# Expert array order: primaries first and overflow arrays last, with the next layer's modulation units moved to the last 24 arrays

A Trainium2 kernel in raw Bass, reviewed for correctness before it was run.

## The reference

~~~python
import jax
import jax.numpy as jnp
from jax import lax
import numpy as np
D_MODEL = 1024
BATCH = 1
SEQ = 128
DEPTH = 2
DEC_BATCH = 1
DEC_SEQ = 128
PAST_LEN = 128
GRID_W = 64
N_EVEN = (DEPTH + 1) // 2
N_ODD = DEPTH // 2
MIX_HALF = D_MODEL // 2
RET_HEADS = 4
RET_DV = MIX_HALF // RET_HEADS
RET_DK = RET_DV // 2
RET_CHUNK = 128
NA_HEADS = 4
NA_DH = MIX_HALF // NA_HEADS
NA_WIN_R = 8
NA_WIN_C = 16
CONV_CH = MIX_HALF
ATT_HEADS = 4
ATT_KV_HEADS = 2
ATT_DH = MIX_HALF // ATT_HEADS
ROPE_THETA = 10000.0
Q_BLOCK = 128
N_EXPERTS = 64
EXPERT_HIDDEN = D_MODEL // 8
SHARED_HIDDEN = EXPERT_HIDDEN
TOP_K = 8
N_GROUPS = 8
TOPK_GROUPS = 4
ROUTED_SCALE = 2.5
DEEPNORM_ALPHA = (2 * DEPTH) ** 0.25
DEEPNORM_BETA = (8 * DEPTH) ** -0.25
LN_EPS = 1e-5
RMS_EPS = 1e-6
EVEN_SIZES = (RET_HEADS * RET_DK, RET_HEADS * RET_DK, RET_HEADS * RET_DV, RET_HEADS * RET_DV,
              NA_HEADS * NA_DH, NA_HEADS * NA_DH, NA_HEADS * NA_DH)
ODD_SIZES = (CONV_CH, CONV_CH, CONV_CH, ATT_HEADS * ATT_DH, ATT_KV_HEADS * ATT_DH, ATT_KV_HEADS * ATT_DH)
IN_EVEN = sum(EVEN_SIZES)
IN_ODD = sum(ODD_SIZES)
MIX_EVEN = RET_HEADS * RET_DV + NA_HEADS * NA_DH
MIX_ODD = CONV_CH + ATT_HEADS * ATT_DH
kernel_name = 'hybrid_prefix_diffusion_trunk_step'
def _split(p, sizes):
    out, s = [], 0
    for n in sizes:
        out.append(p[..., s:s + n])
        s += n
    return out
def layer_norm(x, g, b):
    xf = x.astype(jnp.float32)
    mu = xf.mean(-1, keepdims=True)
    var = jnp.square(xf - mu).mean(-1, keepdims=True)
    return ((xf - mu) * lax.rsqrt(var + LN_EPS) * g + b).astype(x.dtype)
def rms_norm(x, g):
    xf = x.astype(jnp.float32)
    return (xf * lax.rsqrt(jnp.square(xf).mean(-1, keepdims=True) + RMS_EPS) * g).astype(x.dtype)
def head_norm(x):
    xf = x.astype(jnp.float32)
    mu = xf.mean(-1, keepdims=True)
    var = jnp.square(xf - mu).mean(-1, keepdims=True)
    return (xf - mu) * lax.rsqrt(var + LN_EPS)
def adaln(cond, w_mod, b_mod):
    m = jax.nn.silu(cond) @ w_mod + b_mod
    return jnp.split(m, 6, axis=-1)
def modulate(x, shift, scale):
    return x * (1.0 + scale) + shift
def post_norm(x, y, gate, g, b):
    return layer_norm(DEEPNORM_ALPHA * x + (1.0 + gate) * y, g, b)
def attend_blocked(q, k, v):
    B, Lq, Hq, dh = q.shape
    hkv = k.shape[2]
    g = Hq // hkv
    nb = Lq // Q_BLOCK
    scale = dh ** -0.5
    qb = q.reshape(B, nb, Q_BLOCK, hkv, g, dh).transpose(1, 0, 2, 3, 4, 5)
    def blk(qi):
        s = jnp.einsum('bqkgd,blkd->bkgql', qi, k) * scale
        p = jax.nn.softmax(s.astype(jnp.float32), axis=-1).astype(v.dtype)
        return jnp.einsum('bkgql,blkd->bqkgd', p, v)
    o = lax.map(blk, qb)
    return o.transpose(1, 0, 2, 3, 4, 5).reshape(B, Lq, Hq * dh)
def axial_rope(x):
    B, N, H, dh = x.shape
    t = jnp.arange(N)
    row = (t // GRID_W).astype(jnp.float32)
    col = (t % GRID_W).astype(jnp.float32)
    n_freq = dh // 4
    freqs = ROPE_THETA ** (-jnp.arange(n_freq, dtype=jnp.float32) / n_freq)
    ang = jnp.concatenate([row[:, None] * freqs, col[:, None] * freqs], axis=-1)
    cos = jnp.cos(ang)[None, :, None, :]
    sin = jnp.sin(ang)[None, :, None, :]
    x1 = x[..., 0::2].astype(jnp.float32)
    x2 = x[..., 1::2].astype(jnp.float32)
    out = jnp.stack([x1 * cos - x2 * sin, x1 * sin + x2 * cos], axis=-1).reshape(x.shape)
    return out.astype(x.dtype)
def retention_scan(q, k, v, log_gamma, s0):
    q, k, v, s0 = (t.astype(jnp.float32) for t in (q, k, v, s0))
    B, H, L, _ = q.shape
    C = RET_CHUNK
    n = L // C
    def chunks(t):
        return t.reshape(B, H, n, C, t.shape[-1]).transpose(2, 0, 1, 3, 4)
    pos = jnp.arange(C, dtype=jnp.float32)
    lg = log_gamma.astype(jnp.float32)[:, None]
    rel = pos[:, None] - pos[None, :]
    intra = jnp.where(rel >= 0, jnp.exp(lg[..., None] * jnp.maximum(rel, 0.0)), 0.0)
    q_decay = jnp.exp(lg * (pos + 1.0))
    k_decay = jnp.exp(lg * (C - 1.0 - pos))
    chunk_decay = jnp.exp(lg[:, 0] * C)
    def step(s, qkv):
        qc, kc, vc = qkv
        att = jnp.einsum('bhid,bhjd->bhij', qc, kc) * intra
        o = jnp.einsum('bhij,bhjv->bhiv', att, vc) + jnp.einsum('bhid,bhdv->bhiv', qc * q_decay[..., None], s)
        s = s * chunk_decay[:, None, None] + jnp.einsum('bhjd,bhjv->bhdv', kc * k_decay[..., None], vc)
        return s, o
    s, o = lax.scan(step, s0, (chunks(q), chunks(k), chunks(v)))
    o = o.transpose(1, 2, 0, 3, 4).reshape(B, H, L, -1)
    return o, s
def retention_branch(q, k, v, g, decay_logit, s0):
    B, L = q.shape[:2]
    log_gamma = jax.nn.log_sigmoid(decay_logit.astype(jnp.float32))
    qt, kt, vt = (t.transpose(0, 2, 1, 3) for t in (q, k, v))
    o_f, s_f = retention_scan(qt, kt, vt, log_gamma[0], s0[:, 0])
    o_b, s_b = retention_scan(jnp.flip(qt, 2), jnp.flip(kt, 2), jnp.flip(vt, 2), log_gamma[1], s0[:, 1])
    o = (o_f + jnp.flip(o_b, 2)).transpose(0, 2, 1, 3)
    out = (head_norm(o).reshape(B, L, -1) * jax.nn.silu(g.astype(jnp.float32))).astype(g.dtype)
    return out, jnp.stack([s_f, s_b], axis=1)
def na_latent(q, k, v, kc, vc, rpb):
    B, N, H, dh = q.shape
    rows = N // GRID_W
    wr = min(NA_WIN_R, rows)
    wc = NA_WIN_C
    nk = wr * GRID_W
    qg = q.reshape(B, rows, GRID_W, H, dh)
    kg = k.reshape(B, rows, GRID_W, H, dh)
    vg = v.reshape(B, rows, GRID_W, H, dh)
    col = jnp.arange(GRID_W)
    col_start = jnp.clip(col - wc // 2, 0, GRID_W - wc)
    col_in = (col[None, :] >= col_start[:, None]) & (col[None, :] < col_start[:, None] + wc)
    col_off = jnp.clip(col[None, :] - col[:, None] + NA_WIN_C - 1, 0, 2 * NA_WIN_C - 2)
    band_mask = jnp.broadcast_to(col_in[:, None, :], (GRID_W, wr, GRID_W)).reshape(GRID_W, nk)
    scale = dh ** -0.5
    def one_row(r):
        rs = jnp.clip(r - wr // 2, 0, rows - wr)
        qr = lax.dynamic_index_in_dim(qg, r, axis=1, keepdims=False)
        kb = lax.dynamic_slice_in_dim(kg, rs, wr, axis=1).reshape(B, nk, H, dh)
        vb = lax.dynamic_slice_in_dim(vg, rs, wr, axis=1).reshape(B, nk, H, dh)
        row_off = rs + jnp.arange(wr) - r + NA_WIN_R - 1
        bias = rpb[:, row_off[None, :, None], col_off[:, None, :]].reshape(H, GRID_W, nk)
        s_band = jnp.einsum('bqhd,bkhd->bhqk', qr, kb) * scale + bias
        s_band = jnp.where(band_mask, s_band, -jnp.inf)
        s_ctx = jnp.einsum('bqhd,blhd->bhql', qr, kc) * scale
        s = jnp.concatenate([s_band.astype(jnp.float32), s_ctx.astype(jnp.float32)], axis=-1)
        p = jax.nn.softmax(s, axis=-1).astype(v.dtype)
        return (jnp.einsum('bhqk,bkhd->bqhd', p[..., :nk], vb)
                + jnp.einsum('bhql,blhd->bqhd', p[..., nk:], vc))
    out = lax.map(one_row, jnp.arange(rows))
    return out.transpose(1, 0, 2, 3, 4).reshape(B, N, H * dh)
def even_project(h, w_in):
    B, L, _ = h.shape
    qr, kr, vr, gr, qn, kn, vn = _split(h @ w_in, EVEN_SIZES)
    qr = qr.reshape(B, L, RET_HEADS, RET_DK)
    kr = kr.reshape(B, L, RET_HEADS, RET_DK) * (RET_DK ** -0.5)
    vr = vr.reshape(B, L, RET_HEADS, RET_DV)
    qn, kn, vn = (t.reshape(B, L, NA_HEADS, NA_DH) for t in (qn, kn, vn))
    return qr, kr, vr, gr, qn, kn, vn
def even_mixer_ctx(h, w_in, w_out, decay_logit):
    qr, kr, vr, gr, qn, kn, vn = even_project(h, w_in)
    s0 = jnp.zeros((h.shape[0], 2, RET_HEADS, RET_DK, RET_DV), jnp.float32)
    ret, state = retention_branch(qr, kr, vr, gr, decay_logit, s0)
    na = attend_blocked(qn, kn, vn)
    out = jnp.concatenate([ret, na.astype(ret.dtype)], axis=-1) @ w_out
    return out, state, kn, vn
def even_mixer_lat(h, w_in, w_out, decay_logit, rpb, state, kc, vc):
    qr, kr, vr, gr, qn, kn, vn = even_project(h, w_in)
    ret, _ = retention_branch(qr, kr, vr, gr, decay_logit, state)
    na = na_latent(qn, kn, vn, kc, vc, rpb)
    return jnp.concatenate([ret, na.astype(ret.dtype)], axis=-1) @ w_out
def short_conv(u, w):
    up = jnp.pad(u, ((0, 0), (1, 1), (0, 0)))
    return up[:, :-2] * w[0] + up[:, 1:-1] * w[1] + up[:, 2:] * w[2]
def odd_project(h, w_in, conv_w, qn_g, kn_g):
    B, L, _ = h.shape
    b_g, c_g, u, q, k, v = _split(h @ w_in, ODD_SIZES)
    conv = b_g * short_conv(c_g * u, conv_w)
    q = rms_norm(q.reshape(B, L, ATT_HEADS, ATT_DH), qn_g)
    k = rms_norm(k.reshape(B, L, ATT_KV_HEADS, ATT_DH), kn_g)
    v = v.reshape(B, L, ATT_KV_HEADS, ATT_DH)
    return conv, q, k, v
def odd_mixer_ctx(h, w_in, w_out, conv_w, qn_g, kn_g):
    conv, q, k, v = odd_project(h, w_in, conv_w, qn_g, kn_g)
    att = attend_blocked(q, k, v)
    out = jnp.concatenate([conv, att.astype(conv.dtype)], axis=-1) @ w_out
    return out, k, v
def odd_mixer_lat(h, w_in, w_out, conv_w, qn_g, kn_g, kc, vc):
    conv, q, k, v = odd_project(h, w_in, conv_w, qn_g, kn_g)
    q = axial_rope(q)
    k = axial_rope(k)
    keys = jnp.concatenate([k, kc.astype(k.dtype)], axis=1)
    vals = jnp.concatenate([v, vc.astype(v.dtype)], axis=1)
    att = attend_blocked(q, keys, vals)
    return jnp.concatenate([conv, att.astype(conv.dtype)], axis=-1) @ w_out
def moe_ffn(h, router_w, router_b, wg, wu, wd, sg, su, sd):
    shp = h.shape
    x = h.reshape(-1, shp[-1])
    T = x.shape[0]
    scores = jax.nn.sigmoid((x @ router_w).astype(jnp.float32))
    sel = scores + router_b.astype(jnp.float32)
    grp_score = lax.top_k(sel.reshape(T, N_GROUPS, -1), 2)[0].sum(-1)
    _, gidx = lax.top_k(grp_score, TOPK_GROUPS)
    gmask = jax.nn.one_hot(gidx, N_GROUPS).sum(1) > 0
    emask = jnp.repeat(gmask, N_EXPERTS // N_GROUPS, axis=1)
    _, eidx = lax.top_k(jnp.where(emask, sel, -jnp.inf), TOP_K)
    w = jnp.take_along_axis(scores, eidx, axis=-1)
    w = w / w.sum(-1, keepdims=True) * ROUTED_SCALE
    gate = jnp.einsum('tk,tke->te', w, jax.nn.one_hot(eidx, N_EXPERTS, dtype=jnp.float32)).astype(x.dtype)
    hg = jnp.einsum('td,edf->tef', x, wg)
    hu = jnp.einsum('td,edf->tef', x, wu)
    y = jnp.einsum('tef,efd->td', jax.nn.silu(hg) * hu * gate[:, :, None], wd)
    y = y + (jax.nn.silu(x @ sg) * (x @ su)) @ sd
    return y.reshape(shp)
def setup_inputs(seed: int = 0) -> dict:
    key = jax.random.key(seed)
    ks = jax.random.split(key, 30)
    def nrm(k, shape, scale):
        return jax.random.normal(k, shape, jnp.float32) * scale
    gam = 1.0 - 2.0 ** (-5.0 - jnp.arange(RET_HEADS, dtype=jnp.float32))
    base_logit = jnp.log(gam) - jnp.log1p(-gam)
    return {
        'x_prompt': nrm(ks[0], (BATCH, SEQ, D_MODEL), 1.0),
        'x_sample': nrm(ks[1], (DEC_BATCH, DEC_SEQ, D_MODEL), 1.0),
        'c': nrm(ks[2], (DEC_BATCH, D_MODEL), 1.0),
        'state_ret': nrm(ks[3], (DEC_BATCH, N_EVEN, 2, RET_HEADS, RET_DK, RET_DV), 1.0),
        'cache_na_k': nrm(ks[4], (DEC_BATCH, N_EVEN, PAST_LEN, NA_HEADS, NA_DH), 1.0),
        'cache_na_v': nrm(ks[5], (DEC_BATCH, N_EVEN, PAST_LEN, NA_HEADS, NA_DH), 1.0),
        'cache_att_k': nrm(ks[6], (DEC_BATCH, N_ODD, PAST_LEN, ATT_KV_HEADS, ATT_DH), 1.0),
        'cache_att_v': nrm(ks[7], (DEC_BATCH, N_ODD, PAST_LEN, ATT_KV_HEADS, ATT_DH), 1.0),
        'c_ctx': nrm(ks[8], (D_MODEL,), 1.0),
        'w_mod': nrm(ks[9], (DEPTH, D_MODEL, 6 * D_MODEL), 0.2 * D_MODEL ** -0.5),
        'b_mod': nrm(ks[10], (DEPTH, 6 * D_MODEL), 0.01),
        'ln_g': 1.0 + nrm(ks[11], (DEPTH, 2, D_MODEL), 0.02),
        'ln_b': nrm(ks[12], (DEPTH, 2, D_MODEL), 0.02),
        'w_in_even': nrm(ks[13], (N_EVEN, D_MODEL, IN_EVEN), D_MODEL ** -0.5),
        'w_out_even': nrm(ks[14], (N_EVEN, MIX_EVEN, D_MODEL), DEEPNORM_BETA * MIX_EVEN ** -0.5),
        'ret_decay_logit': jnp.broadcast_to(base_logit, (N_EVEN, 2, RET_HEADS)) + nrm(ks[15], (N_EVEN, 2, RET_HEADS), 0.05),
        'na_rpb': nrm(ks[16], (N_EVEN, NA_HEADS, 2 * NA_WIN_R - 1, 2 * NA_WIN_C - 1), 0.1),
        'w_in_odd': nrm(ks[17], (N_ODD, D_MODEL, IN_ODD), D_MODEL ** -0.5),
        'w_out_odd': nrm(ks[18], (N_ODD, MIX_ODD, D_MODEL), DEEPNORM_BETA * MIX_ODD ** -0.5),
        'conv_w': nrm(ks[19], (N_ODD, 3, CONV_CH), 3.0 ** -0.5),
        'q_norm_g': 1.0 + nrm(ks[20], (N_ODD, ATT_DH), 0.02),
        'k_norm_g': 1.0 + nrm(ks[21], (N_ODD, ATT_DH), 0.02),
        'router_w': nrm(ks[22], (DEPTH, D_MODEL, N_EXPERTS), D_MODEL ** -0.5),
        'router_b': nrm(ks[23], (DEPTH, N_EXPERTS), 0.01),
        'exp_w_gate': nrm(ks[24], (DEPTH, N_EXPERTS, D_MODEL, EXPERT_HIDDEN), D_MODEL ** -0.5),
        'exp_w_up': nrm(ks[25], (DEPTH, N_EXPERTS, D_MODEL, EXPERT_HIDDEN), D_MODEL ** -0.5),
        'exp_w_down': nrm(ks[26], (DEPTH, N_EXPERTS, EXPERT_HIDDEN, D_MODEL), DEEPNORM_BETA * EXPERT_HIDDEN ** -0.5),
        'sh_w_gate': nrm(ks[27], (DEPTH, D_MODEL, SHARED_HIDDEN), D_MODEL ** -0.5),
        'sh_w_up': nrm(ks[28], (DEPTH, D_MODEL, SHARED_HIDDEN), D_MODEL ** -0.5),
        'sh_w_down': nrm(ks[29], (DEPTH, SHARED_HIDDEN, D_MODEL), DEEPNORM_BETA * SHARED_HIDDEN ** -0.5),
    }
def reference(x_prompt, x_sample, c, state_ret, cache_na_k, cache_na_v, cache_att_k, cache_att_v, c_ctx,
              w_mod, b_mod, ln_g, ln_b, w_in_even, w_out_even, ret_decay_logit, na_rpb,
              w_in_odd, w_out_odd, conv_w, q_norm_g, k_norm_g, router_w, router_b,
              exp_w_gate, exp_w_up, exp_w_down, sh_w_gate, sh_w_up, sh_w_down):
    ctx_cond = c_ctx[None, None, :]
    lat_cond = c[:, None, :]
    yp, ys = x_prompt, x_sample
    ret_states, na_k, na_v, att_k, att_v = [], [], [], [], []
    for l in range(DEPTH):
        i = l // 2
        mp = adaln(ctx_cond, w_mod[l], b_mod[l])
        ms = adaln(lat_cond, w_mod[l], b_mod[l])
        hp = modulate(yp, mp[0], mp[1])
        hs = modulate(ys, ms[0], ms[1])
        if l % 2 == 0:
            op, st, kp, vp = even_mixer_ctx(hp, w_in_even[i], w_out_even[i], ret_decay_logit[i])
            os_ = even_mixer_lat(hs, w_in_even[i], w_out_even[i], ret_decay_logit[i], na_rpb[i],
                                 state_ret[:, i], cache_na_k[:, i], cache_na_v[:, i])
            ret_states.append(st)
            na_k.append(kp)
            na_v.append(vp)
        else:
            op, kp, vp = odd_mixer_ctx(hp, w_in_odd[i], w_out_odd[i], conv_w[i], q_norm_g[i], k_norm_g[i])
            os_ = odd_mixer_lat(hs, w_in_odd[i], w_out_odd[i], conv_w[i], q_norm_g[i], k_norm_g[i],
                                cache_att_k[:, i], cache_att_v[:, i])
            att_k.append(kp)
            att_v.append(vp)
        yp = post_norm(yp, op, mp[2], ln_g[l, 0], ln_b[l, 0])
        ys = post_norm(ys, os_, ms[2], ln_g[l, 0], ln_b[l, 0])
        moe_w = (router_w[l], router_b[l], exp_w_gate[l], exp_w_up[l], exp_w_down[l], sh_w_gate[l], sh_w_up[l], sh_w_down[l])
        yp = post_norm(yp, moe_ffn(modulate(yp, mp[3], mp[4]), *moe_w), mp[5], ln_g[l, 1], ln_b[l, 1])
        ys = post_norm(ys, moe_ffn(modulate(ys, ms[3], ms[4]), *moe_w), ms[5], ln_g[l, 1], ln_b[l, 1])
    new_state_ret = jnp.stack(ret_states, axis=1)
    new_na_k = jnp.stack(na_k, axis=1)
    new_na_v = jnp.stack(na_v, axis=1)
    new_att_k = jnp.stack(att_k, axis=1)
    new_att_v = jnp.stack(att_v, axis=1)
    return (yp, ys, new_state_ret, new_na_k, new_na_v, new_att_k, new_att_v)
_drawn_inputs = setup_inputs
def setup_inputs(seed=0):
    import zlib
    import numpy as np
    out = dict(_drawn_inputs(seed))
    spreads = {}
    factors = {'na_rpb': 5.042,
     'q_norm_g': 8.0,
     'k_norm_g': 2.813,
     'cache_att_k': 8.0,
     'cache_att_v': 8.0}
    for name, (base, spread) in spreads.items():
        noise = np.random.default_rng([zlib.crc32(name.encode()), seed]).standard_normal(out[name].shape)
        drawn = base * np.exp(spread * noise) if base else spread * noise
        out[name] = jnp.asarray(drawn.astype(out[name].dtype))
    for name, factor in factors.items():
        out[name] = (out[name] * factor).astype(out[name].dtype)
    return out
~~~

## The kernel before

This version passed the check below.

Parts that the change does not touch are left out, as marked.

~~~python
from contextlib import ExitStack
import numpy as np
import concourse.bass as bass
from concourse import mybir
F32 = mybir.dt.float32
F32R = mybir.dt.float32r
ACT = mybir.ActivationFunctionType
ALU = mybir.AluOpType
AX = mybir.AxisListType
P = 128
D = 1024
KC = D // P
G = 2
TOK = G * P
DEPTH = 2
GRID_W = 64
H = 4
DK = 64
KVH = 2
UNIT = 256
COL = 32
EXPERTS = 64
HID = 128
GROUPS = 8
PER_GROUP = EXPERTS // GROUPS
TOPK_GROUPS = 4
ROUTED_SCALE = 2.5
ALPHA = (2 * DEPTH) ** 0.25
LN_EPS = 1e-5
RMS_EPS = 1e-6
ATT_SCALE = float(P) ** -0.5
KEY_SCALE = float(DK) ** -0.5
LOW = -1.0e30
GONE = -3.0e38
MOD_UNITS = 6 * D // UNIT
SEC = D // UNIT
IN_UNITS = (12, 10)
OUT_UNITS = D // UNIT
CAP = 32
PRIMARY = EXPERTS // 2
OVER = 16
ARRAYS = PRIMARY + OVER
BLOCK = 4
BLOCKS = ARRAYS // BLOCK
LEAD = 8
RING = 6
SHARED_SLOT = 4
def sequence():
    out = [("p", i) for i in range(LEAD)]
    for m in range(OVER // 2):
        e = LEAD + 3 * m
        out += [("p", e), ("p", e + 1), ("o", 2 * m), ("p", e + 2), ("o", 2 * m + 1)]
    return out
SEQ = sequence()
NEXT_AT = [j for m in range(OVER // 2) for j in (LEAD + 5 * m + 2, LEAD + 5 * m + 3, LEAD + 5 * m + 4)]
NEXT_LOAD = [NEXT_AT[0] - 1] * 2 + [min(j + 3, ARRAYS - 1) for j in NEXT_AT[:-2]]
def ring_plan():
    slots, users, at = [], [[] for _ in range(RING)], SHARED_SLOT
    def take(item):
        nonlocal at
        slot, at = at % RING, at + 1
        users[slot].append(item)
        return slot, len(users[slot])
    shared = take(-1)
    for j, (kind, _) in enumerate(SEQ):
        slots.append([take(j) for _ in range(2 if kind == "p" else 4)])
    return shared, slots, users
RING_SHARED, RING_SLOTS, RING_USERS = ring_plan()
def loads_of(l, slot, use):
    return 48 * (l * len(RING_USERS[slot]) + use)
HI_AT = (RING - 1) * 3 * D
FEAT_AT = HI_AT + 4 * KC * UNIT
PROJ_AT = FEAT_AT + KC * TOK
SLAB = PROJ_AT + 14 * 512
FIRST_MODS = [(0, n) for n in range(8)]
IN_MODS = [[[(0, 8 + n)] for n in range(11)] + [[(0, 19), (0, 20)]], [[]] * 10]
NORM_MODS = [[(0, n) for n in range(21, 24)], []]
def stream():
    out = [("mod", *m) for m in FIRST_MODS]
    for l in range(DEPTH):
        for n in range(IN_UNITS[l]):
            out += [("in", l, n)] + [("mod", *m) for m in IN_MODS[l][n]]
        out += [("out", l, n) for n in range(OUT_UNITS)]
        out += [("mod", *m) for m in NORM_MODS[l]]
    return out
STREAM = stream()
UNIT_NO = {key: u for u, key in enumerate(STREAM)}
SPLIT = [u for u, key in enumerate(STREAM) if key[0] != "mod"]
SPLIT_NO = {u: s for s, u in enumerate(SPLIT)}
MODS = [key[1:] for key in STREAM if key[0] == "mod"]
MOD_NO = {key: m for m, key in enumerate(MODS)}
FOLDS = [(0, n) for n in (3, 7, 15, 19)]
FOLD_NO = {key: i for i, key in enumerate(FOLDS)}
FOLDED = [n for n in range(MOD_UNITS) if n // SEC % 3 < 2]
def mod_unit(l, n):
    return UNIT_NO["mod", l, n]
def in_unit(l, n):
    return UNIT_NO["in", l, n]
def out_unit(l, n):
    return UNIT_NO["out", l, n]
def in_before(l):
    return sum(IN_UNITS[:l])
def cat_parts(l):
    return sum((4, 3)[:l])
def mods_before(u):
    return sum(mod_unit(*m) < u for m in MODS)
def mod_bank(l, n):
    among = any((l, n) in m for m in IN_MODS[l])
    return (6 if among else 4) + MOD_NO[l, n] % 2
RAW = 4
MOD_RAW = 3
# ... lines 112 to 115 left out
KEPT = dict(ident=128, cos=64, sin=64, window=128, pick=2 * 128, one=1, ln_eps=1, rms_eps=1, fold=2, plus=1,
            before=128, lower=128, number=128, job=64, job_rank=64, slot=32)
EARLY = dict(rel_f=128, rel_b=128, mask_f=128, mask_b=128, pos_row=128, pos_col=2)
def columns(widths, at=0):
# ... lines 120 to 124 left out
KEPT_AT, KEPT_N = columns(KEPT)
EARLY_AT, EARLY_END = columns(EARLY, KEPT_N)
EARLY_N = EARLY_END - KEPT_N
def shape_constants():
# ... lines 129 to 157 left out
    put("before", i[:, None] < i[None, :])
    own = (i // EXPERTS)[:, None] == (i // EXPERTS)[None, :]
    put("lower", own & (i[:, None] < i[None, :]))
    put("number", np.broadcast_to((i % EXPERTS + 1.0)[:, None], (P, P)))
    jobs = np.tile((np.arange(OVER)[:, None] + OVER * np.arange(2)[None, :]).reshape(-1), G)
    of = np.repeat(np.arange(G), 2 * OVER)
    put("job", np.where((i // EXPERTS)[:, None] == of[None, :], jobs[None, :], 1.0e6))
    put("job_rank", CAP * jobs[None, :])
    put("slot", np.arange(1, CAP + 1)[None, :])
    rel = (i[None, :] - i[:, None]).astype(np.float32)
# ... lines 168 to 174 left out
def build(nc, A, O):
    with ExitStack() as ctx:
        def sb(name, shape, dt=F32):
            return ctx.enter_context(nc.sbuf_tensor(name, shape, dt))
        def sem(name):
            return ctx.enter_context(nc.semaphore(name))
# ... lines 181 to 205 left out
        ex = sb("ex", [P, 1152])
        job_rows = sb("job_rows", [P, G * 2 * OVER], mybir.dt.int32)
        small = sb("small", [P, 176])
        decay = sb("decay", [P, 5 * 12])
        ps = ctx.enter_context(nc.psum_tensor("ps", [P, 8, 512], F32))
# ... lines 211 to 255 left out
        z = T(2048, G, D)
        rw = T(6144, KC, EXPERTS)
        rb = T(6656, EXPERTS)
        pf = part(PROJ_AT, 14 * 512)
        def ring(slot):
# ... lines 261 to 285 left out
        slot_h = X(384, 128)
        rank_cols = X(512, 2 * ARRAYS * G).rearrange("p (g u) -> p g u", g=G)
        gate_cols = X(704, 2 * ARRAYS * G).rearrange("p (g u) -> p g u", g=G)
        rank_t = T(6720, P)
        gate_t = T(6848, P)
        sel_from = T(6976, 64)
        sel_job = T(7040, 64)
        job_a = X(896, 64)
        job_b = X(960, 64)
        gscore = X(1024, 16)
# ... lines 296 to 331 left out
        pad_dram = nc.dram_tensor("pad_rows", [GRID_W, H * 3 * 127], F32, kind="Internal").ap()
        def gate_bank(l, g):
            return 4 if g == 0 else (2, 6)[l]
        LOGITS = ps[:, 4, 0:G * EXPERTS]
        RANKS = ps[:, 5, 0:G * EXPERTS]
        def slot_bank(j):
            return 4 + j % 2
        def cat_part(l, part):
            def bank(b):
                return ps[:, b, :].rearrange("p (h t) -> p h t", h=H)
            latent, context = slice(P, TOK), slice(0, P)
            if l == 0:
                return ((bank(3), slice(H, 2 * H), context), (bank(0), slice(H, 2 * H), latent),
                        (bank(6), slice(0, H), context), (bank(7), slice(0, H), latent))[part]
            return ((x_feat[:, 0:H, :], slice(0, H), slice(0, TOK)), (bank(1), slice(H, 2 * H), context),
                    (bank(2), slice(H, 2 * H), latent))[part]
        main_loaded = [sem(f"main_loaded{i}") for i in range(RAW)]
        ring_loaded = [sem(f"ring_loaded{i}") for i in range(RING)]
# ... lines 350 to 397 left out
        def _(sp):
# ... lines 399 to 414 left out
            def load_mod(l, n):
                m, cols = MOD_NO[l, n], slice(n * UNIT, (n + 1) * UNIT)
                slot = m % MOD_RAW
                if m >= MOD_RAW:
# ... lines 419 to 424 left out
                elif slot == 2 and (l, n) not in FIRST_MODS:
                    sp.wait_ge(pad_out, 16)
                    sp.wait_ge(cache_t, 1)
                    sp.wait_ge(k_dec_ready, 1)
                sp.dma_start(mod_raw(l, n), A["w_mod"][l].rearrange("(p k) n -> p k n", k=KC)[:, :, cols]) \
                    .then_inc(mod_loaded[slot], 16)
                sp.dma_start(b_rows[0:G, slot, :], A["b_mod"][l:l + 1, cols].partition_broadcast(G)) \
                    .then_inc(bias_loaded[slot], 16)
            def load_weights(slot, gate, up, down):
# ... lines 434 to 437 left out
            def ring_free(l, slot, use):
                if use > 1:
                    if RING_USERS[slot][use - 2] == -1:
                        sp.wait_ge(sh_done, l + 1)
                    else:
                        sp.wait_ge(down_mm, 2 * (l * ARRAYS + RING_USERS[slot][use - 2] + 1))
                elif slot == RING - 1:
                    sp.wait_ge(cat_lo_done, cat_parts(l + 1))
# ... lines 446 to 449 left out
                elif l > 0:
                    sp.wait_ge(down_mm, 2 * ((l - 1) * ARRAYS + RING_USERS[slot][-1] + 1))
            weights = [A["exp_w_gate"].rearrange("l e (p k) n -> (l e) p (k n)", k=KC),
                       A["exp_w_up"].rearrange("l e (p k) n -> (l e) p (k n)", k=KC),
                       A["exp_w_down"].rearrange("l e p n -> (l e) p n")]
            def load_job(slot, number):
                own, there = bass.ds(number & (DEPTH * EXPERTS - 1), 1), number < DEPTH * EXPERTS
                for w in range(3):
                    sp.dma_start(ring(slot)[:, w], weights[w][own].rearrange("e p n -> (e p) n"), cond=there) \
                        .then_inc(ring_loaded[slot], 16)
            def load_array(l, j):
                kind, i = SEQ[j]
                if kind == "o":
                    sp.wait_ge(jobs_ready, l + 1)
                    cols = [g * 2 * OVER + 2 * i + b for g in range(G) for b in range(2)]
                    numbers = [sp.value_load(job_rows[0:1, c:c + 1], min_val=0, max_val=2 * DEPTH * EXPERTS - 1) for c in cols]
                    for (slot, use), number in zip(RING_SLOTS[j], numbers):
                        ring_free(l, slot, use)
# ... lines 468 to 473 left out
            def load_next(l, n):
# ... lines 475 to 477 left out
                else:
                    sp.wait_ge(sh_done, l)
                    sp.wait_ge(mod_rows_out, len(MODS))
                cols = slice(n * UNIT, (n + 1) * UNIT)
                sp.dma_start(next_raw[n % 2], A["w_mod"][l].rearrange("(p k) n -> p k n", k=KC)[:, :, cols]) \
                    .then_inc(next_loaded[n % 2], 16)
                sp.dma_start(b_rows[0:G, n % 2, :], A["b_mod"][l:l + 1, cols].partition_broadcast(G)).then_inc(next_bias[n % 2], 16)
            for l, n in FIRST_MODS:
                load_mod(l, n)
            for n in range(RAW):
                load_projection(0, n)
            for l in range(DEPTH):
# ... lines 490 to 497 left out
                load_weights(slot, A["sh_w_gate"][l], A["sh_w_up"][l], A["sh_w_down"][l])
                for j in range(ARRAYS):
                    load_array(l, j)
                    for n in range(MOD_UNITS if l + 1 < DEPTH else 0):
                        if j == NEXT_LOAD[n]:
                            load_next(l + 1, n)
                if l + 1 < DEPTH:
                    for n in range(RAW):
                        covered = range(n * KC * UNIT // (3 * D), -(-(n + 1) * KC * UNIT // (3 * D)))
                        sp.wait_ge(down_mm, 2 * (l * ARRAYS + max(RING_USERS[slot][-1] for slot in covered) + 1))
                        load_projection(l + 1, n)
            for g, y in enumerate((O["y_prompt"], O["y_sample"])):
# ... lines 510 to 513 left out
        def _(pool):
# ... lines 515 to 537 left out
            for l in range(DEPTH):
                if l == 1:
# ... lines 540 to 543 left out
                    pool.dma_start(gains[:, 1:2], A["k_norm_g"][0:1].partition_broadcast(P)).then_inc(small_in, 16)
                    with nc.allow_non_contiguous_dma("1,536 values of the convolution"):
                        for w in range(3):
                            pool.dma_start(cv_w[:, w], A["conv_w"][0, w].rearrange("(t p) -> p t", p=P)) \
# ... lines 548 to 576 left out
        def _(act):
# ... lines 578 to 583 left out
            def hi_main_of(s):
# ... lines 585 to 587 left out
                if s == SPLIT_NO[in_unit(1, 0)]:
                    act.wait_ge(slots_mm, ARRAYS)
                nc.scalar.activation(hi_main[:, s % 2, :], raw_main[:, s % RAW, :], ACT.Copy).then_inc(main_hi, 1)
            def split_to(u):
# ... lines 592 to 721 left out
            def experts(l):
                for c in range(0, KC, 2):
                    slots_from(l, 0, c)
                slot_gates(l, 0, 5, P)
                for j in range(ARRAYS):
                    done = l * ARRAYS + j + 1
                    block, a, bank = j // BLOCK, j % BLOCK, slot_bank(j)
                    act.wait_ge(slots_mm, done)
# ... lines 730 to 803 left out
        def _(dve):
            chain = [0]
            V = nc.vector
# ... lines 807 to 811 left out
            def lo_main_of(s):
                dve.wait_ge(main_hi, s + 1)
                V.tensor_tensor(lo_main[:, s % 2, :], raw_main[:, s % RAW, :], hi_main[:, s % 2, :].bitcast(F32), ALU.subtract) \
                    .then_inc(main_lo, 1)
            def split_to(u):
# ... lines 817 to 823 left out
            def mod_row_out(l, n):
                m, sec = MOD_NO[l, n], n // SEC
                slot, bank = m % MOD_RAW, mod_bank(l, n)
                cols = slice((n % SEC) * UNIT, (n % SEC + 1) * UNIT)
                out = gate_row[:, sec // 3, cols] if sec % 3 == 2 else mod_row[:, cols]
                dve.wait_ge(main_used, mod_unit(l, n) + 1)
                dve.wait_ge(bias_loaded[slot], 16 * (m // MOD_RAW + 1))
# ... lines 831 to 845 left out
            def make_x(l, n, shift, scale):
# ... lines 847 to 855 left out
                for g in range(G if n == 0 else 0):
                    dve.wait_ge(x_hi_done, 2 * l + g + 1)
                    V.tensor_tensor(x_lo[:, :, g * P:(g + 1) * P], x_feat[:, :, g * P:(g + 1) * P],
                                    x_hi[:, :, g * P:(g + 1) * P].bitcast(F32), ALU.subtract).then_inc(x_lo_done, 1)
            def cat_lo(l, part):
                dve.wait_ge(cat_hi_done, cat_parts(l) + part + 1)
                source, k, t = cat_part(l, part)
                V.tensor_tensor(x_lo[:, k, t], source, x_hi[:, k, t].bitcast(F32), ALU.subtract).then_inc(cat_lo_done, 1)
            def normalise(s, keys, n):
                den = small[:, 108:112] if keys == P else small[:, 156:160]
# ... lines 866 to 869 left out
            def softmax_in(l, banks):
# ... lines 871 to 873 left out
                link(V.tensor_reduce(mx, ctx, AX.X, ALU.max))
                V.tensor_tensor(sc_ctx, ctx, along(mx, P), ALU.subtract).then_inc(centred, 1)
                dve.wait_ge(scores, 2 * l + 2)
                if l == 0:
# ... lines 878 to 880 left out
                    link(V.tensor_reduce(mx_own, sc_lat, AX.X, ALU.max))
                    V.tensor_tensor(sc_lat, sc_lat, along(mx_own, 2 * P), ALU.subtract).then_inc(centred, 1)
                else:
                    V.tensor_reduce(mx_own, own, AX.X, ALU.max)
                    link(V.tensor_reduce(mx_cached, cached, AX.X, ALU.max))
                    link(V.tensor_tensor(mx_own, mx_own, mx_cached, ALU.max))
                    V.tensor_tensor(sc_lat[:, :, 0:P], own, along(mx_own, P), ALU.subtract)
                    V.tensor_tensor(sc_lat[:, :, P:2 * P], cached, along(mx_own, P), ALU.subtract).then_inc(centred, 1)
            z_conv = conv_o.rearrange("p t g n -> p t (g n)")
            def conv(step):
# ... lines 891 to 909 left out
            def rms_rope():
# ... lines 911 to 930 left out
                link(V.tensor_tensor(t2, lat[:, :, :, :, 1], ang(K("cos")), ALU.mult))
                V.tensor_tensor(ro[:, :, :, :, 0], ro[:, :, :, :, 0], t1, ALU.subtract)
                V.tensor_tensor(ro[:, :, :, :, 1], ro[:, :, :, :, 1], t2, ALU.add).then_inc(roped_ready, 1)
            def fold_norm(l, n):
# ... lines 935 to 945 left out
            def post_norm(l, n, waiting):
                for g in range(G):
# ... lines 948 to 950 left out
                    else:
                        dve.wait_ge(scattered, (l + 1) * ARRAYS)
                        dve.wait_ge(spread_out, 4 * l + 2 * g + 2)
                        norm_sum(n, g, 0)
# ... lines 955 to 963 left out
            def norm_sum(n, g, half):
                c = slice(half * 512, (half + 1) * 512)
                zh = z[:, g, c]
                if n == 0:
# ... lines 968 to 985 left out
                V.tensor_tensor(x_tok[:, g, :], x_tok[:, g, :], ln_b, ALU.add).then_inc(normed, 1)
            def last_norm(l, n):
                dve.wait_ge(ln_in, 32 * (2 * l + n + 1))
                for g in range(G):
                    zg = z[:, g, :]
                    link(V.scalar_tensor_tensor(out=zg, in0=zg, scalar=small[:, 32 + 2 * g:33 + 2 * g], in1=ln_g,
                                                op0=ALU.subtract, op1=ALU.mult))
                    V.scalar_tensor_tensor(out=x_tok[:, g, :], in0=zg, scalar=small[:, 42 + g:43 + g], in1=ln_b,
                                           op0=ALU.mult, op1=ALU.add).then_inc(normed, 1)
            def route(l):
                dve.wait_ge(router_in, 32 * (l + 1))
                dve.wait_ge(sigmoid_out, l + 1)
                sel3 = select.rearrange("p (g e) -> p g e", g=G)
                link(V.tensor_tensor(sel3, score.rearrange("p (g e) -> p g e", g=G), over(rb, G), ALU.add))
                for n in range(G * GROUPS):
                    ins = V.max(top[:, n], select[:, n * PER_GROUP:(n + 1) * PER_GROUP])
                link(ins)
                link(V.tensor_tensor(gscore, top[:, :, 0], top[:, :, 1], ALU.add))
                for g in range(G):
                    ins = V.max(top4[:, g], gscore[:, g * GROUPS:(g + 1) * GROUPS])
                link(ins)
                link(V.memset(top4[:, :, TOPK_GROUPS:GROUPS], GONE / 2))
                for g in range(G):
                    ins = V.match_replace(gtaken[:, g * GROUPS:(g + 1) * GROUPS], top4[:, g],
                                          gscore[:, g * GROUPS:(g + 1) * GROUPS], GONE)
                link(ins)
                link(V.tensor_tensor(gmask, gtaken, gscore, ALU.not_equal))
                link(V.tensor_scalar(gpen, gmask, -LOW, LOW, ALU.mult, ALU.add))
                gsel3 = gsel.rearrange("p (a b) -> p a b", b=PER_GROUP)
                link(V.tensor_tensor(gsel3, select.rearrange("p (a b) -> p a b", b=PER_GROUP), along(gmask, PER_GROUP), ALU.mult))
                link(V.tensor_tensor(gsel3, gsel3, along(gpen, PER_GROUP), ALU.add))
                for g in range(G):
                    ins = V.max(top8[:, g], gsel[:, g * EXPERTS:(g + 1) * EXPERTS])
                link(ins)
                for g in range(G):
                    ins = V.match_replace(taken[:, g * EXPERTS:(g + 1) * EXPERTS], top8[:, g],
                                          gsel[:, g * EXPERTS:(g + 1) * EXPERTS], GONE)
                link(ins)
                link(V.tensor_tensor(chosen, taken, gsel, ALU.not_equal))
                V.memset(small[:, 49:50], 0.0).then_inc(chosen_ready, 1)
                link(V.tensor_tensor(taken, chosen, score, ALU.mult))
                taken3 = taken.rearrange("p (g e) -> p g e", g=G)
                link(V.tensor_reduce(wsum, taken3, AX.X, ALU.add))
                link(V.reciprocal(wsum, wsum))
                link(V.tensor_tensor(taken3, taken3, along(wsum, EXPERTS), ALU.mult))
                link(V.tensor_scalar(taken, taken, ROUTED_SCALE, None, ALU.mult))
            def token_rows(l):
                for b in range(2 * G):
                    dve.wait_ge(rows_hi, 2 * G * l + b + 1)
                    g, half = b // 2, b % 2
                    out, hi = (x[:, g, half * 4:half * 4 + 4] for x in (x_rows[1], x_rows[0]))
                    V.tensor_tensor(out, ps[:, b, :].rearrange("p (k f) -> p k f", k=4), hi.bitcast(F32), ALU.subtract) \
                        .then_inc(rows_lo, 1)
            def primaries(cols, of):
                of3 = of.rearrange("p (g e) -> p g e", g=G)
                lead, m = 2 * LEAD, OVER // 2
                V.tensor_copy(cols[:, :, 0:lead], of3[:, :, 0:lead])
                to = cols[:, :, lead:].rearrange("p g (m n) -> p g m n", m=m)
                of4 = of3[:, :, lead:].rearrange("p g (m n) -> p g m n", m=m)
                V.tensor_copy(to[:, :, :, 0:4], of4[:, :, :, 0:4])
                link(V.tensor_copy(to[:, :, :, 6:8], of4[:, :, :, 4:6]))
            def picks(l, block):
                n = l * BLOCKS + block
                if block > 0:
                    dve.wait_ge(slot_t, l * ARRAYS + (block - 1) * BLOCK)
                cols = slice(2 * BLOCK * block, 2 * BLOCK * (block + 1))
                for g in range(G):
                    of = rank_cols[:, g, cols].rearrange("p (a u) -> p a u", u=2)
                    to = pick_at[:, block % 2, :, g]
                    ins = V.tensor_tensor(to, of.unsqueeze(3).broadcast_to([P, BLOCK, 2, CAP]),
                                          K("slot").unsqueeze(1).unsqueeze(1).broadcast_to([P, BLOCK, 2, CAP]), ALU.is_equal)
                ins.then_inc(picks_ready, 1)
                dve.wait_ge(picks_ready, 2 * n + 1)
            def pick_gates(l, block):
                if block > 0:
                    dve.wait_ge(gates_slot, l * BLOCKS + block)
                cols = slice(2 * BLOCK * block, 2 * BLOCK * (block + 1))
                to4 = pick_gate.rearrange("p a (g u n) -> p a g u n", g=G, u=2)
                for g in range(G):
                    of = gate_cols[:, g, cols].rearrange("p (a u) -> p a u", u=2)
                    ins = V.tensor_tensor(to4[:, :, g], pick_at[:, block % 2, :, g].bitcast(F32),
                                          of.unsqueeze(3).broadcast_to([P, BLOCK, 2, CAP]), ALU.mult)
                ins.then_inc(picks_ready, 1)
            def slots_from(l, block, c):
                dve.wait_ge(gathered[1], (l * BLOCKS + block) * KC // 2 + c // 2 + 1)
                V.tensor_copy(x_slots[:, block % 2, c].rearrange("p a (g n) -> p a g n", g=G),
                              ps[:, 7, :].rearrange("p (g a n) -> p a g n", g=G, a=BLOCK)).then_inc(slots_out[1], 1)
            def shared(l):
                for g in range(G):
                    dve.wait_ge(sh_silu_out, G * l + g + 1)
                    V.tensor_tensor(sh_h[:, g], sh_silu[:, g], ps[:, 6 + g, HID:2 * HID], ALU.mult).then_inc(sh_h_ready, 1)
            def over_jobs(l, step, bank):
                dve.wait_ge(over_mm, 3 * l + step + 1)
                if step == 0:
                    count = ps[:, bank, 0:1]
                    V.tensor_scalar(tiles_a, count, float(CAP), None, ALU.is_gt)
                    V.tensor_scalar(tiles_b, count, 2.0 * CAP, None, ALU.is_gt)
                    link(V.tensor_scalar(tiles, count, 3.0 * CAP, None, ALU.is_gt))
                    link(V.tensor_tensor(tiles_a, tiles_a, tiles_b, ALU.add))
                    link(V.tensor_tensor(tiles, tiles_a, tiles, ALU.add))
                    V.tensor_copy(rank_t, ps[:, bank, P:2 * P])
                    V.tensor_copy(gate_t, ps[:, bank, 2 * P:3 * P]).then_inc(over_out, 1)
                elif step == 1:
                    dve.wait_ge(over_out, 3 * l + 1)
                    V.tensor_copy(first, ps[:, bank, 0:1])
                    V.tensor_scalar(rank_from, ps[:, bank, 0:1], float(CAP), -float(CAP), ALU.mult, ALU.add)
                    link(V.tensor_tensor(beyond, tiles, ps[:, bank, 0:1], ALU.add))
                    V.tensor_scalar(rank_t, rank_t, rank_from, None, ALU.add)
                    link(V.tensor_scalar(sel_from, K("job"), first, None, ALU.is_ge))
                    V.scalar_tensor_tensor(out=sel_job, in0=K("job"), scalar=beyond, in1=sel_from, op0=ALU.is_lt, op1=ALU.mult) \
                        .then_inc(over_out, 1)
                else:
                    m = OVER // 2
                    for g in range(G):
                        to = [x[:, g, 2 * LEAD:].rearrange("p (m n) -> p m n", m=m) for x in (rank_cols, gate_cols)]
                        c = slice(2 * OVER * g, 2 * OVER * (g + 1))
                        V.tensor_tensor(job_a[:, c], ps[:, bank, 0:64][:, c], K("job_rank")[:, c], ALU.subtract)
                        for o in range(2):
                            of = job_a[:, c].rearrange("p (m o b) -> p m o b", m=m, o=2)[:, :, o]
                            og = ps[:, bank, 64:128][:, c].rearrange("p (m o b) -> p m o b", m=m, o=2)[:, :, o]
                            copied = V.tensor_copy(to[1][:, :, 4 + 4 * o:6 + 4 * o], og)
                            if o == 0:
                                link(copied)
                            V.tensor_copy(to[0][:, :, 4 + 4 * o:6 + 4 * o], of)
                    number = ps[:, bank, 128:192]
                    link(V.tensor_scalar(job_b, number, 0.0, DEPTH * EXPERTS + 1.0, ALU.is_equal, ALU.mult))
                    V.scalar_tensor_tensor(out=job_rows[:, :], in0=number, scalar=l * EXPERTS - 1.0, in1=job_b,
                                           op0=ALU.add, op1=ALU.add).then_inc(jobs_ready, 1)
                    dve.wait_ge(jobs_ready, l + 1)
                    V.memset(small[:, 49:50], 0.0).then_inc(over_out, 1)
            def next_row(n, bank):
                sec, cols = n // SEC, slice((n % SEC) * UNIT, (n % SEC + 1) * UNIT)
                out = gate_row[:, sec // 3, cols] if sec % 3 == 2 else next_rows[:, n % 2]
                dve.wait_ge(next_bias[n % 2], 16 * (n // 2 + 1))
                dve.wait_ge(next_mm, n + 1)
                src = ps[:, bank, 0:UNIT]
                if sec % 3 == 0:
                    V.tensor_tensor(out, src, b_rows[:, n % 2, :], ALU.add).then_inc(next_out, 1)
                else:
                    V.scalar_tensor_tensor(out=out, in0=src, scalar=K("plus"), in1=b_rows[:, n % 2, :],
                                           op0=ALU.add, op1=ALU.add).then_inc(next_out, 1)
            def next_fold_out(n, bank):
                sec, q = n // SEC, n % SEC
                if sec % 3 < 2:
                    k = FOLDED.index(n)
                    dve.wait_ge(next_fold, k + 1)
                    rows = slice(COL * q, COL * (q + 1))
                    V.tensor_copy(mod_feat[rows, 2 * (sec // 3) + sec % 3].rearrange("p k g -> p (k g)"),
                                  ps[rows, bank, TOK:TOK + KC * G]).then_inc(next_feat, 1)
            def experts(l):
                dve.wait_ge(ranks_mm, l + 1)
                link(V.scalar_tensor_tensor(out=rank, in0=RANKS, scalar=1.0, in1=chosen, op0=ALU.add, op1=ALU.mult))
                primaries(rank_cols, rank)
                picks(l, 0)
                shared(l)
                primaries(gate_cols, taken)
                pick_gates(l, 0)
                for c in range(1, KC, 2):
                    slots_from(l, 0, c)
                for j in range(ARRAYS):
                    done = l * ARRAYS + j + 1
                    block, a, bank = j // BLOCK, j % BLOCK, slot_bank(j)
                    if a == 0 and block + 1 < BLOCKS:
                        picks(l, block + 1)
                        pick_gates(l, block + 1)
                    dve.wait_ge(silu_out, done)
                    dve.wait_ge(gates_slot_out, l * BLOCKS + block + 1)
                    V.scalar_tensor_tensor(out=slot_h, in0=slot_silu, scalar=slot_gate[:, block % 2, a:a + 1],
                                           in1=ps[:, bank, HID:2 * HID], op0=ALU.mult, op1=ALU.mult).then_inc(h_ready, 1)
                    if block + 1 < BLOCKS:
                        slots_from(l, block + 1, 2 * a + 1)
                    if j < 2:
                        norm_tokens(l, 0, j)
                    if j < 3:
                        over_jobs(l, j, bank)
                    if l + 1 < DEPTH and j in NEXT_AT:
                        n = NEXT_AT.index(j)
                        next_row(n, bank)
                        if n > 0:
                            next_fold_out(n - 1, bank)
                    for c in range(2):
                        dve.wait_ge(o_hi_out, 2 * (done - 1) + c + 1)
                        cols = slice(c * 512, (c + 1) * 512)
                        V.tensor_tensor(o_lo[:, cols], ps[:, 6 + c, :], o_hi[:, cols].bitcast(F32), ALU.subtract).then_inc(o_lo_out, 1)
            link(V.memset(cond_pad[:, :, :], 0.0))
            dve.wait_ge(cond_ready, 1)
# ... lines 1172 to 1174 left out
            link(V.tensor_scalar(decay[:, 48:60], decay[:, 0:12], 0.0, None, ALU.min))
            V.tensor_tensor(decay[:, 48:60], decay[:, 48:60], decay[:, 36:48], ALU.subtract).then_inc(decay_ready, 1)
            dve.wait_ge(decay_ready, 2)
            dve.wait_ge(early_in, 16)
# ... lines 1179 to 1191 left out
            for l in range(DEPTH):
# ... lines 1193 to 1232 left out
                if l == 0:
# ... lines 1234 to 1246 left out
                    for g in range(G):
                        for h in range(H):
                            ins = V.scalar_tensor_tensor(out=even_gate(h, g), in0=ps[:, 6 + g, h * P:(h + 1) * P],
                                                         scalar=mv[:, 4 * g + h, 0:1], in1=even_gate(h, g),
                                                         op0=ALU.subtract, op1=ALU.mult)
                    link(ins)
                    for g in range(G):
# ... lines 1254 to 1279 left out
        def _(pe):
# ... lines 1281 to 1331 left out
            def by_features(u, bank):
                w = [t[:, SPLIT_NO[u] % 2, :].rearrange("p (k n) -> p k n", k=KC) for t in (hi_main, lo_main)]
                for t in range(2):
                    c = slice(t * P, (t + 1) * P)
                    if t == 0:
                        pe.wait_ge(main_hi, SPLIT_NO[u] + 1)
# ... lines 1338 to 1344 left out
            def by_tokens(u, bank):
                w = [t[:, SPLIT_NO[u] % 2, :].rearrange("p (k n) -> p k n", k=KC) for t in (hi_main, lo_main)]
                for g in range(G):
                    c = slice(g * P, (g + 1) * P)
                    if g == 0:
                        pe.wait_ge(main_hi, SPLIT_NO[u] + 1)
# ... lines 1351 to 1453 left out
            def scatter(l, j):
                done = l * ARRAYS + j + 1
                pe.wait_ge(o_lo_out, 2 * done)
                pe.wait_ge(slot_t_out, 2 * done)
                for c in range(2):
                    cols = slice(c * 512, (c + 1) * 512)
                    for o in (o_hi, o_lo):
                        for g in range(G):
                            rows = slice(g * 2 * CAP, (g + 1) * 2 * CAP)
                            ins = mm(ps[:, 2 * g + c, :], put_at[rows, j % 2, :], o[rows, cols], False,
                                     j == ARRAYS - 1 and o is o_lo)
                ins.then_inc(scattered, 1)
            def tile_slots(j):
                own = [slot for slot, _ in RING_SLOTS[j]]
                return own * 2 if len(own) == 2 else own
            def experts(l):
# ... lines 1470 to 1475 left out
                slot_gates(l, 0, 5, P)
                for j in range(ARRAYS):
                    now = l * ARRAYS + j
                    block, a, bank = j // BLOCK, j % BLOCK, slot_bank(j)
                    slots = tile_slots(j)
# ... lines 1481 to 1491 left out
                    elif 5 <= j < 9:
                        pe.wait_ge(spread_out, 4 * l + j - 4)
                    if l + 1 < DEPTH and j - 2 in NEXT_AT:
                        n = NEXT_AT.index(j - 2)
                        pe.wait_ge(next_out, n + 1)
                        pe.wait_ge(next_feat, sum(f < n for f in FOLDED))
# ... lines 1498 to 1522 left out
                    elif j < 7:
                        spread(l, j - 3, bank)
                    if l + 1 < DEPTH and j in NEXT_AT:
                        next_mods(NEXT_AT.index(j), bank)
                    for i in range(2):
                        if block + 1 < BLOCKS:
# ... lines 1529 to 1534 left out
                        ins.then_inc(down_mm, 1)
                scatter(l, ARRAYS - 1)
            pe.wait_ge(consts_in, 16)
            for l in range(DEPTH):
# ... lines 1539 to 1652 left out
                for g in range(G):
                    for k in range(KC):
                        ins = mm(LOGITS[:, g * EXPERTS:(g + 1) * EXPERTS], x_feat[:, k, g * P:(g + 1) * P], rw[:, k], k == 0, k == KC - 1)
                ins.then_inc(logits, 1)
                shared_up(l)
# ... lines 1658 to 1661 left out
_INS = ['x_prompt', 'x_sample', 'c', 'state_ret', 'cache_na_k', 'cache_na_v', 'cache_att_k', 'cache_att_v', 'c_ctx',
# ... lines 1663 to 1665 left out
_OUTS = [('y_prompt', (1, 128, 1024)), ('y_sample', (1, 128, 1024)), ('state', (1, 1, 2, 4, 64, 128)),
         ('na_k', (1, 1, 128, 4, 128)), ('na_v', (1, 1, 128, 4, 128)),
         ('att_k', (1, 1, 128, 2, 128)), ('att_v', (1, 1, 128, 2, 128))]
def kernel(**inputs):
# ... lines 1670 to 1675 left out
    for name, a in arrays.items():
        ins[name] = nc.dram_tensor(f"in_{name}", a.shape, mybir.dt.from_np(a.dtype), kind="ExternalInput").ap()
    outs = {name: nc.dram_tensor(f"out_{name}", shape, F32, kind="ExternalOutput").ap() for name, shape in _OUTS}
# ... lines 1679 to 1682 left out
~~~

## The change

The expert loop now runs all 32 primary arrays before the 16 overflow arrays instead of weaving them together from array 8 on. Rank and gate columns then lie in plain order, so `primaries` becomes one copy, and the third step of `over_jobs` becomes one subtraction and one copy for both groups. The overflow jobs are needed much later, which leaves more time to compute them and read them back. The 24 modulation units of the next layer move to arrays 24 to 47, one per array, and their loads still follow `NEXT_LOAD`.

~~~diff
--- before.py
+++ after.py
@@ -41,19 +41,14 @@
 OVER = 16
 ARRAYS = PRIMARY + OVER
 BLOCK = 4
 BLOCKS = ARRAYS // BLOCK
-LEAD = 8
 RING = 6
 SHARED_SLOT = 4
 def sequence():
-    out = [("p", i) for i in range(LEAD)]
-    for m in range(OVER // 2):
-        e = LEAD + 3 * m
-        out += [("p", e), ("p", e + 1), ("o", 2 * m), ("p", e + 2), ("o", 2 * m + 1)]
-    return out
+    return [("p", i) for i in range(PRIMARY)] + [("o", i) for i in range(OVER)]
 SEQ = sequence()
-NEXT_AT = [j for m in range(OVER // 2) for j in (LEAD + 5 * m + 2, LEAD + 5 * m + 3, LEAD + 5 * m + 4)]
+NEXT_AT = list(range(ARRAYS - MOD_UNITS, ARRAYS))
 NEXT_LOAD = [NEXT_AT[0] - 1] * 2 + [min(j + 3, ARRAYS - 1) for j in NEXT_AT[:-2]]
 def ring_plan():
     slots, users, at = [], [[] for _ in range(RING)], SHARED_SLOT
     def take(item):
@@ -1037,14 +1032,9 @@
                     V.tensor_tensor(out, ps[:, b, :].rearrange("p (k f) -> p k f", k=4), hi.bitcast(F32), ALU.subtract) \
                         .then_inc(rows_lo, 1)
             def primaries(cols, of):
                 of3 = of.rearrange("p (g e) -> p g e", g=G)
-                lead, m = 2 * LEAD, OVER // 2
-                V.tensor_copy(cols[:, :, 0:lead], of3[:, :, 0:lead])
-                to = cols[:, :, lead:].rearrange("p g (m n) -> p g m n", m=m)
-                of4 = of3[:, :, lead:].rearrange("p g (m n) -> p g m n", m=m)
-                V.tensor_copy(to[:, :, :, 0:4], of4[:, :, :, 0:4])
-                link(V.tensor_copy(to[:, :, :, 6:8], of4[:, :, :, 4:6]))
+                link(V.tensor_copy(cols[:, :, 0:EXPERTS], of3))
             def picks(l, block):
                 n = l * BLOCKS + block
                 if block > 0:
                     dve.wait_ge(slot_t, l * ARRAYS + (block - 1) * BLOCK)
@@ -1094,20 +1084,11 @@
                     link(V.tensor_scalar(sel_from, K("job"), first, None, ALU.is_ge))
                     V.scalar_tensor_tensor(out=sel_job, in0=K("job"), scalar=beyond, in1=sel_from, op0=ALU.is_lt, op1=ALU.mult) \
                         .then_inc(over_out, 1)
                 else:
-                    m = OVER // 2
-                    for g in range(G):
-                        to = [x[:, g, 2 * LEAD:].rearrange("p (m n) -> p m n", m=m) for x in (rank_cols, gate_cols)]
-                        c = slice(2 * OVER * g, 2 * OVER * (g + 1))
-                        V.tensor_tensor(job_a[:, c], ps[:, bank, 0:64][:, c], K("job_rank")[:, c], ALU.subtract)
-                        for o in range(2):
-                            of = job_a[:, c].rearrange("p (m o b) -> p m o b", m=m, o=2)[:, :, o]
-                            og = ps[:, bank, 64:128][:, c].rearrange("p (m o b) -> p m o b", m=m, o=2)[:, :, o]
-                            copied = V.tensor_copy(to[1][:, :, 4 + 4 * o:6 + 4 * o], og)
-                            if o == 0:
-                                link(copied)
-                            V.tensor_copy(to[0][:, :, 4 + 4 * o:6 + 4 * o], of)
+                    of, og = (ps[:, bank, 64 * x:64 * x + 64].rearrange("p (g n) -> p g n", g=G) for x in range(2))
+                    V.tensor_tensor(rank_cols[:, :, EXPERTS:], of, K("job_rank").rearrange("p (g n) -> p g n", g=G), ALU.subtract)
+                    V.tensor_copy(gate_cols[:, :, EXPERTS:], og)
                     number = ps[:, bank, 128:192]
                     link(V.tensor_scalar(job_b, number, 0.0, DEPTH * EXPERTS + 1.0, ALU.is_equal, ALU.mult))
                     V.scalar_tensor_tensor(out=job_rows[:, :], in0=number, scalar=l * EXPERTS - 1.0, in1=job_b,
                                            op0=ALU.add, op1=ALU.add).then_inc(jobs_ready, 1)
~~~

## The check

The check is the build for the chip, then a run in the instruction-level simulator with its race detector on. The run must end, and the outputs must be finite and agree with the reference within bounds. The ways it can end:

A. it passes
B. a data race: two accesses to the same memory (SBUF, PSUM or DRAM) that nothing orders, a PSUM bank conflict among them
C. a semaphore race: a wait that different increments can meet, or an increment or clear that is not ordered with a wait and can change what the wait sees
D. deadlock or hang: instructions wait on each other for ever, whether the build finds the cycle, the simulator stops, or the run times out
E. NaN or inf turns up in an output or on the way
F. wrong values: finite, but they differ from the reference by more than the check allows
G. a read of memory that was never written or still holds another tile's data, or an access out of bounds
H. the build refuses the kernel: no space, an operand or instruction that the hardware rules do not allow, or a check of the builder such as low-precision accumulation
I. the chip stops the program with an error

## The review, before the run

**Columns and layout.** `rank_cols` and `gate_cols` hold 2 × 96 columns. `cols[:, :, 0:EXPERTS]` takes 64 per group, which is 2 × PRIMARY, and `[:, :, EXPERTS:]` takes 32, which is 2 × OVER. `of` and `og` split PSUM columns 0:64 and 64:128 into 2 × 32, and `job_rank` splits the same way. Array j reads columns 2j and 2j+1, so the new layout agrees with `SEQ`. Safe.

**Order on VectorE.** The overflow columns are written at j = 2. Their first reader is `picks(l, 8)`, issued at j = 28 on the same engine. The later `link(V.tensor_scalar(job_b, ...))` and the wait on `jobs_ready` lie between them. Each instruction has at most one PSUM tensor input. Safe.

**Job numbers.** SP reads `job_rows` after `sp.wait_ge(jobs_ready, l + 1)`, now at array 32. Safe.

**Ring counts.** `ring_plan` and `loads_of` derive from `SEQ`, and 129 slots are taken per layer as before. The first uses of the slots are unchanged because the first eight arrays were primaries already. Safe in count.

**Banks.** Consecutive `NEXT_AT` entries existed before (10, 11, 12). The bank parity and the `j - 2 in NEXT_AT` waits still fit.

**Load order against consumption order (least trust).** SP runs in program order: `load_array(l, j)`, then every `load_next` with `j == NEXT_LOAD[n]`. Now `NEXT_AT[n]` = 24 + n. For n ≥ 2, `NEXT_LOAD[n]` = `NEXT_AT[n-2] + 3` = 25 + n, capped at 47. Unit n is thus consumed at array 24 + n but loaded only after the weights of array 25 + n. That is harmless only if `load_array(25 + n)` does not need array 24 + n to finish.

The shared weights take ring position 4, and primary j takes positions 5 + 2j and 6 + 2j.

- Units 2 to 6: arrays 27 to 31 are primaries with two slots each. They wait for the down matmuls of the array three back. Safe.
- Unit 7: array 32 takes positions 69–72, which are slots 3, 4, 5 and 0. Their earlier users are arrays 29 and 30. Unit 7 is consumed at 31. Safe.
- Unit 8: array 33 takes positions 73–76, which are slots 1, 2, 3 and 4. Slots 1 and 2 were last used by array 31, but slots 3 and 4 belong to array 32. `ring_free` therefore waits for `down_mm` ≥ 2·(32 + 1) = 66. `load_next(1, 8)` stands behind this wait, because `NEXT_LOAD[8]` = 30 + 3 = 33.

On the PE, array 32 runs `next_mods(NEXT_AT.index(j), bank)` with n = 8, ahead of the loop that ends in `ins.then_inc(down_mm, 1)`. `next_mods` multiplies by unit 8 of `w_mod`, so it needs the load that SP has not issued. Its body is not shown, but `next_row` shows the same dependence: it waits for `next_bias[0]` ≥ 16·(8 // 2 + 1) = 80, and the fifth increment comes from `load_next(1, 8)`. `down_mm` stops at 64, SP waits for 66, and the PE waits for SP. VectorE then stalls in `next_row`. The cycle closes in layer 0, the only layer with `l + 1 < DEPTH`.

The old order avoided this. When a unit's load came one array late (unit 2 consumed at 12, loaded after 13), array 13 was a primary with two slots. Its slots belonged to array 11, not 12. Two four-slot arrays in a row in a ring of six were never produced.

**Before that point.** No unordered access or bad value was found in arrays 0 to 31. The remaining doubt is in lines not shown, such as another use of the removed `LEAD`.

Chances: A 3%, B 2%, C 1%, D 90%, E 0.5%, F 1%, G 1%, H 1%, I 0.5%.

Forecast: D.

## The result

The version deadlocked.

~~~text
DeadlockException: Deadlock detected!
simulate(): machine quiescent with 52 timeline(s) still parked — deadlock:
  core 0 I-11646: parked on DeviceAcquire { device: Engine { engine: PE, component: WAIT_STAGE }, role: OTHER, parts: DeviceParts { mask: 65535, mode: 0 } }
  core 0 I-11646: parked on SemWait { wait: SyncWait { sync_type: semaphore, id: 116, ant_name: Some("next_loaded0"), wait_mode: sem_ge_imm, wait_value: Some(80), wait_reg: None }, receive_overhead_ns: 29 }
  core 0 I-11647: parked on DeviceAcquire { device: Engine { engine: PE, component: WAIT_STAGE }, role: OTHER, parts: DeviceParts { mask: 65535, mode: 0 } }
  core 0 I-11648: parked on DeviceAcquire { device: Engine { engine: PE, component: WAIT_STAGE }, role: OTHER, parts: DeviceParts { mask: 65535, mode: 0 } }
  core 0 I-11649: parked on DeviceAcquire { device: Engine { engine: PE, component: WAIT_STAGE }, role: OTHER, parts: DeviceParts { mask: 65535, mode: 0 } }
  core 0 I-11650: parked on DeviceAcquire { device: Engine { engine: PE, component: WAIT_STAGE }, role: OTHER, parts: DeviceParts { mask: 65535, mode: 0 } }
  core 0 I-11651: parked on DeviceAcquire { device: Engine { engine: PE, component: WAIT_STAGE }, role: OTHER, parts: DeviceParts { mask: 65535, mode: 0 } }
  core 0 I-11652: parked on DeviceAcquire { device: Engine { engine: PE, component: WAIT_STAGE }, role: OTHER, parts: DeviceParts { mask: 65535, mode: 0 } }
  core 0 I-11653: parked on DeviceAcquire { device: Engine { engine: PE, component: WAIT_STAGE }, role: OTHER, parts: DeviceParts { mask: 65535, mode: 0 } }
  core 0 I-11655: parked on DeviceAcquire { device: Engine { engine: PE, component: ISSUE_QUEUE }, role: OTHER, parts: DeviceParts { mask: 65535, mode: 0 } }
  core 0 I-4371: parked on SemWait { wait: SyncWait { sync_type: semaphore, id: 228, ant_name: Some("normed"), wait_mode: sem_ge_imm, wait_value: Some(4), wait_reg: None }, receive_overhead_ns: 8 }
  core 0 I-4982: parked on SemWait { wait: SyncWait { sync_type: semaphore, id: 151, ant_name: Some("down_mm"), wait_mode: sem_ge_imm, wait_value: Some(65), wait_reg: None }, receive_overhead_ns: 8 }
  core 0 I-4984: parked on DeviceAcquire { device: Engine { engine: Activation, component: WAIT_STAGE }, role: OTHER, parts: DeviceParts { mask: 65535, mode: 0 } }
  core 0 I-4986: parked on DeviceAcquire { device: Engine { engine: Activation, component: WAIT_STAGE }, role: OTHER, parts: DeviceParts { mask: 65535, mode: 0 } }
[cut]
~~~

## The repair

A later version passed the same check. Against the failing version:

~~~diff
--- before.py
+++ after.py
@@ -42,19 +42,19 @@
 ARRAYS = PRIMARY + OVER
 BLOCK = 4
 BLOCKS = ARRAYS // BLOCK
 RING = 6
 SHARED_SLOT = 4
 def sequence():
     return [("p", i) for i in range(PRIMARY)] + [("o", i) for i in range(OVER)]
 SEQ = sequence()
 NEXT_AT = list(range(ARRAYS - MOD_UNITS, ARRAYS))
-NEXT_LOAD = [NEXT_AT[0] - 1] * 2 + [min(j + 3, ARRAYS - 1) for j in NEXT_AT[:-2]]
+NEXT_LOAD = [NEXT_AT[0] - 1] * 2 + [min(j + 1, ARRAYS - 1) for j in NEXT_AT[:-2]]
 def ring_plan():
     slots, users, at = [], [[] for _ in range(RING)], SHARED_SLOT
     def take(item):
         nonlocal at
         slot, at = at % RING, at + 1
         users[slot].append(item)
         return slot, len(users[slot])
     shared = take(-1)
     for j, (kind, _) in enumerate(SEQ):
~~~

## Why

The cycle comes from two changed lines and one kept line:

- The new `sequence` puts 16 overflow arrays, four ring slots each, in a row.
- The new `NEXT_AT = list(range(ARRAYS - MOD_UNITS, ARRAYS))` lets array 24 + n consume unit n.
- The kept `NEXT_LOAD` line, with `min(j + 3, ARRAYS - 1)`, loads unit n ≥ 2 after the weights of array 25 + n, up to the cap of 47.

For n from 2 to 22, unit n is therefore consumed one array before the array whose weights precede its load. That works only while those weights do not need array 24 + n to finish.

The ring decides whether they do. Primary j takes positions 5 + 2j and 6 + 2j, so array 31 takes 67 and 68. Array 32 takes 69 to 72, and array 33 takes 73 to 76, which are slots 1, 2, 3 and 4. The previous user of a slot is six positions back. For array 33 that is array 31 on slots 1 and 2, and array 32 on slots 3 and 4.

**SP, in code order (layer 0).** `load_array(0, 32)`, `load_next(1, 7)`, `load_array(0, 33)`, `load_next(1, 8)`. Inside `load_array(0, 33)`, slot 3 reaches `ring_free`, which waits for `down_mm` ≥ 2·(32 + 1) = 66. `load_next(1, 8)` stands behind that wait.

**PE, in code order.** Array 31, then in array 32 `next_mods(NEXT_AT.index(j), bank)` with n = 8, then the down matmuls of array 32 that end in `ins.then_inc(down_mm, 1)`.

The PE waits for unit 8. Only SP can issue that load, and SP is held earlier in its own program by the down matmuls of array 32. Those come later in the PE's program than the wait.

The tool's numbers agree. `next_loaded[0]` gets 16 for each even unit, so `next_loaded0` ≥ 80 is the fifth load, unit 8. The `down_mm` ≥ 65 waiter wants 2·32 + 1, the first down increment of array 32. `ring_free` asks only for even values, so this is another waiter. It stands next to entries of the Activation engine, and its own entry names no engine.

In the old order unit 2 was consumed at array 12 and loaded after array 13. Arrays 11 and 12 fill six slots between them, so array 13 reused the slots of array 11. There the late load did no harm.

**Repair.** One line changes: `j + 3` becomes `j + 1`. Unit n ≥ 2 is now loaded after the weights of array 23 + n, one array before its use. From array 33 on, an array's slots come from the two arrays before it; those of array 32 come from arrays 29 and 30. The weights of array 23 + n thus wait at most for array 22 + n, which the PE finishes before it asks for unit n. Unit 8 is loaded after array 31, whose slots belonged to array 28.

This cures the order itself. No wait was weakened and no semaphore removed. The same arithmetic covers units 9 to 22, which had the same fault one array later each: unit 22 stood behind array 47, which waits for array 46, its own consumer. `min` no longer cuts anything, since the largest value is 46. The later version passed, so the changes to `primaries` and `over_jobs` have nothing to do with the failure.

**Not settled.** The list is cut before any entry that can be tied to SP, so its wait for 66 is derived from the code. The engine and role of the `normed` ≥ 4 waiter are not shown, and neither are the waits at the head of `load_next`.

## On a chip

It would hang on a chip too: the cycle lies in the kernel's own semaphore waits and in the program order of two engines. The Trainium skill's "Debugging Trainium Hangs" lists an unsatisfiable set of semaphore waits as a cause of kernel hangs, ending in an execution timeout. No chip run is shown.

## The review in hindsight

The review was right, and named the array, the unit and the SP wait. The deciding step was to set SP's program order beside the ring's previous users: "slots 3 and 4 belong to array 32. `ring_free` therefore waits for `down_mm` ≥ 2·(32 + 1) = 66. `load_next(1, 8)` stands behind this wait". It did not stop at units 2 to 7, which are harmless, but went on to the first array whose predecessor also takes four slots.

The wait inside `next_mods` was in a part left out, so the review inferred it from `next_row` and `next_bias[0]` ≥ 80. The tool shows the PE on `next_loaded0` ≥ 80, the same fifth load. The comparison with the old order, where array 13 reused the slots of array 11, also holds. No real flaw appears.

## What to carry to other kernels

When the order of work in a loop changes, recompute every table of offsets tuned to the old order, here `NEXT_LOAD` against `NEXT_AT`. For each load, list what the issuing engine must wait for ahead of it in its own program, and check that none of those waits needs the consumer of that load to finish. Do this at the first place where big users of a ring follow each other: six slots with four per array make an array depend on the one directly before it, while two per array reach three back.
